# A change to a kernel

A Trainium2 kernel in Tile. Each change is traced through the code before it is run; then its result is given, and at the end why.

## The inputs

From the reference program:

~~~python
D_MODEL = 1024
BATCH = 1
SEQ = 512
DEPTH = 2
N_Q_HEADS = 8
N_KV_HEADS = 2
HEAD_DIM = 64
Q_GROUP = N_Q_HEADS // N_KV_HEADS
WINDOW = 128
BLOCK = 128
ROPE_THETA = 500000.0
ROT_DIM = HEAD_DIM // 4
ATTN_WIDTH = N_Q_HEADS * HEAD_DIM
KV_WIDTH = N_KV_HEADS * HEAD_DIM
NEG_INF = -1e30
CONV_WIDTH = D_MODEL // 2
CONV_K = 3
SSM_WIDTH = D_MODEL // 2
SSM_GROUP = 16
SSM_GROUPS = SSM_WIDTH // SSM_GROUP
SSM_STATE = 64
DT_MIN = 1e-3
DT_MAX = 1e-1
N_BRANCH = 3
GATE_WIDTH = N_BRANCH * D_MODEL
FFN_HIDDEN = -(-8 * D_MODEL // (3 * 256)) * 256
NORM_EPS = 1e-6
IN_SIZES = (ATTN_WIDTH, KV_WIDTH, KV_WIDTH, CONV_WIDTH, CONV_WIDTH, CONV_WIDTH, SSM_WIDTH, GATE_WIDTH)
IN_COLS = sum(IN_SIZES)
IN_SPLITS = tuple(int(v) for v in np.cumsum(IN_SIZES)[:-1])
kernel_name = "hybrid_gated_swa_conv_s5_block"
~~~

The reference program's inputs, by name, type and shape:

~~~text
x: float32 [1, 512, 1024]
norm_mix: float32 [2, 1024]
w_in: float32 [2, 1024, 5888]
b_gate: float32 [2, 3072]
attn_sinks: float32 [2, 8]
w_attn_o: float32 [2, 512, 1024]
conv_w: float32 [2, 3, 512]
w_conv_o: float32 [2, 512, 1024]
ssm_a_re: float32 [2, 32, 64]
ssm_a_im: float32 [2, 32, 64]
ssm_b_re: float32 [2, 32, 64, 16]
ssm_b_im: float32 [2, 32, 64, 16]
ssm_c_re: float32 [2, 32, 16, 64]
ssm_c_im: float32 [2, 32, 16, 64]
ssm_d: float32 [2, 512]
ssm_log_dt: float32 [2, 32]
w_ssm_glu: float32 [2, 512, 512]
w_ssm_o: float32 [2, 512, 1024]
w_mix_o: float32 [2, 1024, 1024]
norm_ffn: float32 [2, 1024]
w_ffn_in: float32 [2, 1024, 5632]
w_ffn_out: float32 [2, 2816, 1024]
norm_final: float32 [1024]
~~~

## The kernel

This version passes the check below. Parts that the changes do not touch are left out, as marked.

~~~python
from contextlib import ExitStack
import numpy as np
import concourse.bass as bass
import concourse.tile as tile
from concourse import mybir
from concourse._compat import with_exitstack
F32 = mybir.dt.float32
F32R = mybir.dt.float32r
I32 = mybir.dt.int32
AF = mybir.ActivationFunctionType
ALU = mybir.AluOpType
PSUM = bass.MemoryType.PSUM
P = 128
D = 1024
S = 512
DEPTH = 2
KT = D // P
NH = 8
NKV = 2
HD = 64
NB = S // P
ROT = 16
HALF = ROT // 2
THETA = 500000.0
CW = 512
GRP = 16
NSTATE = 64
TJ = 4
NCK = S // TJ
FFN = 2816
EPS = 1e-6
SSM_AT = [
# ... lines 33 to 37 left out
TAB_AT = [(0, 3), (20, 21)]
ATT_AT, ATT_LAG = (0, 1, 3, 5, 7), 4
FGROUPS = [(0, 6), (6, 12), (12, 18), (18, 22)]
NPLAIN = 5
NF = FFN // P
HS = S // 2
OFF_K, OFF_V, OFF_CB, OFF_CC, OFF_CX, OFF_U, OFF_G = 512, 640, 768, 1280, 1792, 2304, 2816
V_NM, V_NF, V_BG, V_CW, V_SD, V_SK, V_LEN = 0, 8, 16, 40, 52, 56, 64
V_FIN = DEPTH * V_LEN
V_ALL = V_FIN + 8
@with_exitstack
def hybrid_kernel(ctx, tc, xin, wst, wsp, vec, ssp, ssb, sbt, cst, out):
    nc = tc.nc
    V, A, T = nc.vector, nc.scalar, nc.tensor
    cp = ctx.enter_context(tc.tile_pool(name="cp", bufs=1))
    wp = ctx.enter_context(tc.tile_pool(name="wp", bufs=3))
    up = ctx.enter_context(tc.tile_pool(name="up", bufs=1))
    sp = ctx.enter_context(tc.tile_pool(name="sp", bufs=2))
    ps = ctx.enter_context(tc.tile_pool(name="ps", bufs=1, space=PSUM))
    dr = ctx.enter_context(tc.tile_pool(name="dr", bufs=1, space=bass.MemoryType.DRAM))
    NU2 = 62
    NHI, NLO, NRAW, AHEAD = 5, 5, 5, 2
    def u2(shape, dt=F32, name="u2"):
        return up.tile(shape, dt, tag="u2", bufs=NU2, name=name)
    def mmps(shape, name):
        return ps.tile(shape, F32, tag="mm", bufs=4, name=name)
    def auxps(shape, name):
        return ps.tile(shape, F32, tag="aux", bufs=4, name=name)
    def small(shape, name, dt=F32, bufs=2):
        return sp.tile(shape, dt, tag=name, bufs=bufs, name=name)
    vecs = cp.tile([P, V_ALL], F32, name="vecs")
    csts = cp.tile([P, 4 * P + NB * ROT + 2 * GRP], F32, name="csts")
    mask = csts[:, 0 : 3 * P]
    ident = csts[:, 3 * P : 4 * P]
    rope = csts[:, 4 * P : 4 * P + NB * ROT].rearrange("p (n two e) -> p n two e", n=NB, two=2)
    same_h = csts[:, 4 * P + NB * ROT :].rearrange("p (g h) -> p g h", g=2)
    ones = cp.tile([P, P], F32, name="ones")
    nc.gpsimd.memset(ones, 1.0)
    A.activation(small([P, 1], "warm"), ones[:, 0:1], AF.Square)
    pwarm = mmps([P, P], "pwarm")
    for _ in range(9):
        T.matmul(pwarm, ones, ones, start=True, stop=True)
    items = []
    def plan(*sizes):
        for n in sizes:
            items.append((plan.chunks, n))
            plan.chunks += 1
    plan.chunks = 0
    pairs = 0
    for l in range(DEPTH):
        plan(*[1024] * 22)
        for b in range(3):
            plan(*([1024] * KT + [S] * 12 if b == 2 else [1024] * 2 + [S, 1024] * 6 + [S] * 2))
        plan(*[1024] * KT)
        for f0, f1 in FGROUPS:
            for f in range(f0, f1):
                if f < NPLAIN:
                    plan(1024, 1024)
                else:
                    items.append((pairs, None))
                    pairs += 1
            per = 8 // (f1 - f0)
            plan(*[per * (f1 - f0) * P] * (8 // per))
    plan(1024)
    ready = []
    loaded = [0]
    raws = []
    def wraw(name="raw", dt=F32):
        return wp.tile([P, 1024], dt, tag="raw", bufs=NRAW, name=name)
    def whi(name="whi", dt=F32R):
        return wp.tile([P, 1024], dt, tag="whi", bufs=NHI, name=name)
    def wlo(name="wlo", dt=F32R):
        return wp.tile([P, 1024], dt, tag="wlo", bufs=NLO, name=name)
    def fetch_chunk(queue=nc.sync, parts=1):
        i, n = items[loaded[0]]
        loaded[0] += 1
        if n is None:
            r1, r2, r4 = wraw("r1"), wraw("r2"), u2([P, S], F32, "r4")
            queue.dma_start(r2, wsp[i, :, 1024:2048])
            queue.dma_start(r1, wsp[i, :, 0:1024])
            nc.gpsimd.dma_start(r2, wsp[i, :, 2048:3072], accum_op=ALU.add)
            queue.dma_start(r4, wsp[i, :, 2048 : 2048 + S])
            raws.append((r1, r2, r4))
            return None
        raw = wraw()
        n //= parts
        cuts = [slice(j * n, (j + 1) * n) for j in range(parts)]
        for c in cuts:
            dma = queue.dma_start(raw[:, c], wst[i, :, c])
        raws.append((raw, cuts))
        return dma
    def lo_of(lo, raw, hi):
        V.tensor_tensor(out=lo, in0=raw, in1=hi.bitcast(F32), op=ALU.subtract)
        return lo
    def item_steps():
        if not raws:
            fetch_chunk()
        got = raws.pop(0)
        if len(got) == 2:
            raw, cuts = got
            hi, lo = whi(), wlo()
            for c in cuts:
                A.copy(hi[:, c], raw[:, c])
                yield
                lo_of(lo[:, c], raw[:, c], hi[:, c])
                yield
            ready.append((hi, lo))
            return
        r1, r2, r4 = got
        a, b = slice(0, S), slice(S, 2 * S)
        h1 = whi("h1")
        A.copy(h1, r1)
        r3 = wraw("r3")
        V.tensor_tensor(out=r3[:, a], in0=r2[:, a], in1=r1[:, a], op=ALU.add)
        V.tensor_tensor(out=r3[:, b], in0=r3[:, a], in1=r1[:, b], op=ALU.add)
        yield
        h2 = whi("h2")
        A.copy(h2, r2)
        p1 = (h1, lo_of(wlo("l1"), r1, h1))
        yield
        h3 = whi("h3")
        A.copy(h3, r3)
        p2 = (h2, lo_of(wlo("l2"), r2, h2))
        yield
        h4 = u2([P, S], F32R, "h4")
        A.copy(h4, r4)
        p3 = (h3, lo_of(wlo("l3"), r3, h3))
        yield
        p4 = (h4, lo_of(u2([P, S], F32R, "l4"), r4, h4))
        part = lambda p, c: (p[0][:, c], p[1][:, c])
        ready.append(
            dict(a11=part(p1, a), a12=part(p1, b), s1=part(p2, a), s3=part(p2, b),
                 s2=part(p3, a), s4=part(p3, b), a22=part(p4, a))
        )
    def load_chunk():
        for _ in item_steps():
            pass
    def next_is_pair(n=0):
        i = loaded[0] - len(raws) + n
        return i < len(items) and items[i][1] is None
    def chunk():
        while len(ready) <= AHEAD and (raws or loaded[0] < len(items)) and not next_is_pair():
            load_chunk()
        if not ready:
            load_chunk()
        return ready.pop(0)
    def mm3(o, w, x, start, stop, more=False):
        (wh, wl), (xh, xl) = w, x
        for i, (a, b) in enumerate(((wh, xh), (wh, xl), (wl, xh))):
            T.matmul(o, a, b, start=start and i == 0, stop=stop and i == 2, skip_group_check=more)
    def gemm(o, w, kcols, xs):
        n = len(xs)
        for k in range(n):
            c = kcols(k)
            mm3(o, (w[0][:, c], w[1][:, c]), xs[k], k == 0, k == n - 1)
    def split(src, scale, shape=(P, S), hi=None, lo=None, on_v=False):
        if hi is None:
            hi, lo = u2(list(shape), F32R, "hi"), u2(list(shape), F32R, "lo")
        if scale is None:
            A.copy(hi, src)
            V.tensor_tensor(out=lo, in0=src, in1=hi.bitcast(F32), op=ALU.subtract)
        else:
            if on_v:
                V.tensor_scalar(out=hi, in0=src, scalar1=scale, scalar2=None, op0=ALU.mult)
            else:
                A.activation(hi, src, AF.Copy, scale=scale)
            V.scalar_tensor_tensor(
                out=lo, in0=src, scalar=scale, in1=hi.bitcast(F32), op0=ALU.mult, op1=ALU.subtract
            )
        return hi, lo
    def norm_accumulate(x, ssum, n=S):
        sq = u2([P, n], F32, "sq")
        A.activation(sq, x, AF.Square)
        if ssum is None:
            return sq
        V.tensor_tensor(out=ssum, in0=ssum, in1=sq, op=ALU.add)
        return ssum
    def norm_steps(ssum, got, n=NB, bank=auxps):
        pm = bank([P, n], "pm")
        parts = ssum if isinstance(ssum, list) else [ssum]
        for i in range(n):
            for j, part in enumerate(parts):
                T.matmul(
                    pm[:, i : i + 1], part[:, i * P : (i + 1) * P], ones[:, 0:1],
                    start=j == 0, stop=j == len(parts) - 1,
                )
        ms = small([P, n], "n_ms")
# ... lines 225 to 241 left out
        for i in range(n):
            T.transpose(pr[:, i * P : (i + 1) * P], y[:, i : i + 1].to_broadcast([P, P]), ident)
        got += [y, pr]
        yield
    def broadcast_of(pr, want_r2=False):
        rb = u2([P, S], F32, "rb")
        A.copy(rb, pr)
        r2 = None
        if want_r2:
            r2 = u2([P, S], F32, "r2")
            V.tensor_tensor(out=r2, in0=rb, in1=rb, op=ALU.mult)
        return rb, r2
    def vcol(l, base, i):
        return vecs[:, l * V_LEN + base + i : l * V_LEN + base + i + 1]
    def ts(out, in0, s1, s2, o0, o1=None):
        if s2 is None:
            V.tensor_scalar(out=out, in0=in0, scalar1=s1, scalar2=None, op0=o0)
        else:
            V.tensor_scalar(out=out, in0=in0, scalar1=s1, scalar2=s2, op0=o0, op1=o1)
        return out
    def tt(out, a, b, op):
        V.tensor_tensor(out=out, in0=a, in1=b, op=op)
        return out
    def stt(out, a, s, b, o0, o1):
        V.scalar_tensor_tensor(out=out, in0=a, scalar=s, in1=b, op0=o0, op1=o1)
        return out
    KC = lambda k: slice(k * P, (k + 1) * P)
    PARTS = [(g2, j) for g2 in range(2) for j in range(TJ)]
    def rows_of_part(g2, j):
        return slice((g2 * TJ + j) * GRP, (g2 * TJ + j + 1) * GRP)
    xt = [u2([P, S], F32, "x") for _ in range(KT)]
    fetch_chunk(nc.scalar, 2)
    for k in range(KT):
        nc.sync.dma_start(xt[k], xin[:, k])
        if k == 0:
            nc.sync.dma_start(vecs, vec)
        if k == 3:
            fetch_chunk()
    xg = []
    first = item_steps()
    with tc.manual_schedule(engines={mybir.EngineType.DVE, mybir.EngineType.Activation}):
        for k in range(KT):
            if k == 4:
                load_chunk()
                third = fetch_chunk()
            if k < 2:
                next(first)
            xg.append(split(xt[k], vcol(0, V_NM, k), on_v=k < 4))
            if k < 2:
                next(first)
            if k == 1:
                next(first, None)
    with tc.issue_after(third.ins):
        nc.sync.dma_start(csts, cst)
    def u_products(ssum):
        pus, got = [auxps([P, S], "pu") for _ in range(4)], []
        norm = norm_steps(ssum, got, bank=mmps)
        for kk in range(4):
            w = chunk()
            for k2 in range(2):
                k = 2 * kk + k2
                for o in range(4):
                    c = slice(k2 * S + o * P, k2 * S + (o + 1) * P)
                    mm3(pus[o], (w[0][:, c], w[1][:, c]), xg[k], k == 0, k == KT - 1)
                if k == 5:
                    next(norm)
        return pus, norm, got
    def u_evacuated(pus, norm, got):
        next(norm)
        rb, r2 = broadcast_of(got[1], True)
        uts = []
        for o in range(4):
            if o % 2 == 0:
                both = whi("uts", F32).rearrange("p (o q c) -> p o q c", o=2, q=4)
            u = u2([P, TJ, NCK], F32, "uperm")
            tt(
                u.rearrange("p j c -> p c j"), pus[o].rearrange("p (c j) -> p c j", j=TJ),
                rb.rearrange("p (c j) -> p c j", j=TJ), ALU.mult,
            )
            ut = both[:, o % 2]
            for g2, jr in PARTS:
                (nc.sync if o == 3 else nc.gpsimd).dma_start(ut[rows_of_part(g2, jr)], u[g2::2, TJ - 1 - jr])
            uts.append(ut)
        return uts, got[0], rb, r2
    def q_products(pq, ws, kks, ns):
        for kk in kks:
            for n in ns:
                for k in (2 * kk, 2 * kk + 1):
                    c = slice((k % 2) * S, (k % 2) * S + S)
                    mm3(
                        pq[n], [xg[k][i][:, n * P : (n + 1) * P] for i in range(2)],
                        [ws[kk][i][:, c] for i in range(2)], k == 0, k == KT - 1,
                    )
    def first_products(ssum):
        u = u_products(ssum)
        pq, ws = [mmps([P, S], "pqb") for _ in range(NB - 1)], [chunk()]
        q_products(pq, ws, [0], range(NB - 1))
        u = u_evacuated(*u)
        ws.append(chunk())
        q_products(pq, ws, [1], range(NB - 1))
        pq.append(mmps([P, S], "pqb"))
        q_products(pq, ws, [0, 1], [NB - 1])
        return u + ((pq, ws),)
    load_chunk()
    ssum = None
    for k in range(KT):
        ssum = norm_accumulate(xt[k], ssum)
    uts, rcol, rb, r2, qprod = first_products(ssum)
    NQ = 16
    LQ = DEPTH * NQ
    sspt = cp.tile([P, 3, LQ], F32, name="sspt")
    with tc.issue_after(third.ins):
        nc.sync.dma_start(sspt, ssp)
    hb = cp.tile([P, DEPTH, 24], F32, name="hb")
    sink8 = cp.tile([P, DEPTH, NH], F32, name="sink8")
    for l in range(DEPTH):
# ... lines 358 to 360 left out
    def tiny(dt=F32, shape=(P, LQ)):
        _n[0] += 1
        return cp.tile(list(shape), dt, name=f"ssm_c{_n[0]}")
    def tmp(dt=F32, shape=(P, LQ)):
        return sp.tile(list(shape), dt, tag="ssm_tmp", bufs=8, name="ssm_tmp")
    MAGIC = 12582912.0
    def round_of(x, factor):
        k = tmp()
        ts(k, x, factor, MAGIC, ALU.mult, ALU.add)
        k2 = tmp()
        ts(k2, k, MAGIC, None, ALU.subtract)
        return k2
    def exp_of(x0):
# ... lines 374 to 383 left out
        ei = sp.tile([P, LQ], I32, tag="ssm_ei", bufs=1, name="ssm_ei")
# ... lines 385 to 401 left out
        def poly(n0):
            cs = [(-1) ** i / fact[2 * i + n0] for i in range(7)]
            p = ts(tmp(), h2, cs[6], None, ALU.mult)
            for i in range(5, 0, -1):
                p = stt(tmp(), p, cs[i], h2, ALU.add, ALU.mult)
            return p, cs[0]
# ... lines 408 to 412 left out
    def double_angle(c, s):
        s2 = stt(tiny(), s, 2.0, c, ALU.mult, ALU.mult)
        t = tt(tmp(), s, s, ALU.mult)
        c2 = ts(tiny(), t, -2.0, 1.0, ALU.mult, ALU.add)
        return c2, s2
# ... lines 418 to 421 left out
    pw = cp.tile([P, 2, TJ + 1, LQ], F32, name="pw")
# ... lines 423 to 426 left out
    for lo_, hi_, by in ((2, 3, 1), (3, 5, 2)):
        n = hi_ - lo_
        dst = [pw[:, i, lo_:hi_] for i in range(2)]
        src = [pw[:, i, lo_ - by : hi_ - by] for i in range(2)]
        m = [pw[:, i, by : by + 1].to_broadcast([P, n, LQ]) for i in range(2)]
        t1 = sp.tile([P, 4, LQ], F32, tag="pw_t1", bufs=1, name="pw_t1")
        t2 = sp.tile([P, 4, LQ], F32, tag="pw_t2", bufs=1, name="pw_t2")
# ... lines 434 to 455 left out
    cph, sph = c1_, s1_
    r4 = er
    for _ in range(2):
        cph, sph = double_angle(cph, sph)
        r4 = tt(tiny(), r4, r4, ALU.mult)
    pf = cp.tile([P, 2, TJ, LQ], F32, name="pf")
    fb = [f.unsqueeze(1).to_broadcast([P, TJ, LQ]) for f in (f_re, f_im)]
    p1 = [pw[:, i, 1 : TJ + 1] for i in range(2)]
    t1 = sp.tile([P, TJ, LQ], F32, tag="pw_t1", bufs=1, name="pw_t1")
    t2 = sp.tile([P, TJ, LQ], F32, tag="pw_t2", bufs=1, name="pw_t2")
# ... lines 466 to 474 left out
    pfs = cp.tile([P, 2, P], F32, name="pfs")
    A.copy(pfs, pft)
    pfd = dr.tile([TJ, DEPTH, NQ, 2, 2, NSTATE], F32, name="pfd")
    nc.sync.dma_start(pfd.rearrange("j l q i g s -> (j l q) (i g s)"), pfs.rearrange("p i n -> p (i n)"))
    bd = cp.tile([P, 2, NQ, 2, GRP], F32, name="bd")
    nc.gpsimd.memset(bd, 0.0)
    kpad = cp.tile([P, 2, 2 * TJ - 1, GRP], F32, name="kpad")
    nc.gpsimd.memset(kpad, 0.0)
    def cplx(o_re, o_im, a, b, t1, t2):
        tt(t1, a[0], b[0], ALU.mult)
        tt(t2, a[1], b[1], ALU.mult)
        tt(o_re, t1, t2, ALU.subtract)
        tt(t1, a[0], b[1], ALU.mult)
        tt(t2, a[1], b[0], ALU.mult)
        tt(o_im, t1, t2, ALU.add)
    def cplx_apart(o, a, b, shape, neg_im=False):
        t = u2([P, 2] + shape[1:], F32, "apt")
        t1, t2 = t[:, 0], t[:, 1]
        for i in range(2):
            tt(t1, a[0], b[i], ALU.mult)
            tt(t2, a[1], b[1 - i], ALU.mult)
            for g2 in range(2):
                rows = slice(g2 * 64, g2 * 64 + 64)
                if i == 0:
                    tt(o[0][rows, :, g2], t1[rows], t2[rows], ALU.subtract)
                elif neg_im:
                    stt(o[1][rows, :, g2], t1[rows], -1.0, t2[rows], ALU.mult, ALU.subtract)
                else:
                    tt(o[1][rows, :, g2], t1[rows], t2[rows], ALU.add)
    def ssm_params(l, store):
        qs = slice(l * NQ, (l + 1) * NQ)
        b_c = wraw("b_c").rearrange("p (i q h) -> p i q h", i=4, q=NQ)
        with tc.issue_after(third.ins):
            nc.sync.dma_start(b_c, ssb[:, l])
        fb = [f[:, qs].unsqueeze(2).to_broadcast([P, NQ, GRP]) for f in (f_re, f_im)]
        cplx_apart([bd[:, 0], bd[:, 1]], [b_c[:, 0], b_c[:, 1]], fb, [P, NQ, GRP])
        store.append(b_c)
    def ssm_tables(l, half, store):
        nq = NQ // 2
        qs = slice(l * NQ + half * nq, l * NQ + (half + 1) * nq)
        tc_, tn_ = (wlo("tab", F32).rearrange("p (q c) -> p q c", q=nq) for _ in range(2))
        store.append((tc_, tn_))
        V.memset(tc_[:, :, 0:1], 1.0)
        V.memset(tn_[:, :, 0:1], 0.0)
        c, s = cph[:, qs], sph[:, qs]
        n = 1
        while n < NCK:
            t1 = u2([P, nq, NCK // 2], F32, "tabt")[:, :, :n]
            t2 = u2([P, nq, NCK // 2], F32, "tabt")[:, :, :n]
            ang = [v.unsqueeze(2).to_broadcast([P, nq, n]) for v in (c, s)]
            cplx(tc_[:, :, n : 2 * n], tn_[:, :, n : 2 * n], [tc_[:, :, :n], tn_[:, :, :n]], ang, t1, t2)
            n *= 2
            if n < NCK:
                s2, c2, t = small([P, nq], "ph_s"), small([P, nq], "ph_c"), small([P, nq], "ph_t")
                stt(s2, s, 2.0, c, ALU.mult, ALU.mult)
                tt(t, s, s, ALU.mult)
                ts(c2, t, -2.0, 1.0, ALU.mult, ALU.add)
                c, s = c2, s2
            if n == NCK // 2:
                yield
        yield
    def ssm_octet(l, o, ut, store, yso):
        b_c = store[0]
        bt, pt = u2([P, 2, 4, NSTATE], F32, "bt"), u2([P, 4, 2, NSTATE], F32, "pt")
        nc.sync.dma_start(bt, sbt[:, l, :, 4 * o : 4 * o + 4])
        for g2, j in PARTS:
            nc.sync.dma_start(
                pt[rows_of_part(g2, j)],
                pfd[j, l, 4 * o : 4 * o + 4, :, g2].unsqueeze(0).to_broadcast([GRP, 4, 2, NSTATE]),
            )
        qs = slice(4 * o, 4 * o + 4)
        q0 = l * NQ + 4 * o
        shape = [P, 4, TJ, GRP]
        apart = [P, 4, 2, TJ, GRP]
        flat = lambda x, q: x[:, q].rearrange("p g j h -> p (g j h)")
        def powers(j0):
            return [
                pw[:, i, j0 : j0 + TJ, q0 : q0 + 4].rearrange("p j q -> p q j").unsqueeze(3).to_broadcast(shape)
                for i in range(2)
            ]
        cl = [u2(apart, F32, "cl") for _ in range(2)]
        vt = [u2([P, 4, 2, NSTATE], F32, "vt") for _ in range(2)]
        for t in cl + vt:
            nc.gpsimd.memset(t, 0.0)
        cplx_apart(
            cl, [b_c[:, 2 + i, qs].unsqueeze(2).to_broadcast(shape) for i in range(2)], powers(0), shape, neg_im=True
        )
        yield
        cplx_apart(vt, [bt[:, i] for i in range(2)], [pt[:, :, i] for i in range(2)], [P, 4, NSTATE])
        yield
        pk = auxps([P, 2, TJ, GRP], "pk")
        for i in range(2):
            for q in range(4):
                T.matmul(
                    pk.rearrange("p g j h -> p (g j h)")[32 * q : 32 * q + 32],
                    bd[:, i, 4 * o + q].rearrange("p g h -> p (g h)"), flat(cl[i], q), start=i == 0, stop=i == 1,
                )
        stt(kpad[:, :, TJ - 1], same_h, vcol(l, V_SD, o), pk[:, :, 0], ALU.mult, ALU.add)
        A.copy(kpad[:, :, TJ:], pk[:, :, 1:])
        kd = dr.tile([2, GRP, 4, 2, (2 * TJ - 1) * GRP], F32, tag="kd", bufs=2, name="kd")
        nc.gpsimd.dma_start(
            kd.rearrange("g h q e n -> q (g h) (e n)"), kpad.rearrange("p g j h -> p (g j h)")
        )
        mt = u2([P, 4, 2, TJ * GRP], F32, "mt")
        for g2, jr in PARTS:
            nc.gpsimd.dma_start(
                mt[rows_of_part(g2, jr)],
                kd[g2, :, :, :, jr * GRP : (jr + TJ) * GRP],
            )
        yield
        pv = [auxps([P, 4, NCK], "pvv") for _ in range(2)]
        for i in range(2):
            for q in range(4):
                T.matmul(pv[i][:, q], vt[i][:, q].rearrange("p g s -> p (g s)"), ut[:, q], start=True, stop=True)
        tab = store[1 + o // 2]
        qt = slice((o % 2) * 4, (o % 2) * 4 + 4)
        tcs = [tab[i][:, qt] for i in range(2)]
        s4 = lambda name: u2([P, 4, NCK], F32, name)
        rt, w, t1, t2 = s4("s_r"), s4("s_w"), s4("s_t"), s4("s_t")
        A.copy(rt, r4[:, q0 : q0 + 4].unsqueeze(2).to_broadcast([P, 4, NCK]))
        V.memset(rt[:, :, 0:1], 0.0)
        z = [s4("s_z"), s4("s_z")]
        f2 = lambda x: x.rearrange("p q c -> p (q c)")
        for i in range(2):
            tt(t1, pv[i], tcs[0], ALU.mult)
            tt(t2, pv[1 - i], tcs[1], ALU.mult)
            tt(w, t1, t2, ALU.subtract if i else ALU.add)
            V.tensor_tensor_scan(
                out=f2(z[i]), data0=f2(rt), data1=f2(w), initial=0.0, op0=ALU.mult, op1=ALU.add
# ... lines 604 to 606 left out
        yield
        py = auxps([P, 4, NCK], "py")
        yj = u2([P, 4, NCK], F32, "yj")
        for q in range(4):
            T.matmul(py[:, q], mt[:, q].rearrange("p g n -> p (g n)"), ut[:, q], start=True, stop=False)
            for i in range(2):
                T.matmul(
                    py[:, q, 1:NCK], flat(cl[i], q), xs[i][:, q, 0 : NCK - 1], start=False, stop=(i == 1),
                )
        A.copy(yj, py)
        yd = u2([P, S], F32, "yd")
        for g2, j in PARTS:
            nc.gpsimd.dma_start(yd[g2::2, j * NCK : (j + 1) * NCK], yj[rows_of_part(g2, j)])
        yield
        y2 = u2([P, S], F32, "y2")
        A.activation(y2, yd, AF.Square)
        ts(y2, y2, 0.044715, 1.0, ALU.mult, ALU.add)
        tt(y2, y2, yd, ALU.mult)
        A.activation(y2, y2, AF.Tanh, scale=float(np.sqrt(2.0 / np.pi)))
        stt(yd, y2, 1.0, yd, ALU.add, ALU.mult)
        yield
        yso[o] = (yd, split(yd, 0.5))
        yield
    def ssm_layer(l, uts, yso):
        store = []
        ssm_params(l, store)
        yield
        octets = [ssm_octet(l, o, uts[o], store, yso) for o in range(4)]
        tabs = [ssm_tables(l, half, store) for half in range(2)]
        for t in range(max(SSM_AT[3]) + 1):
            for half in range(2):
                if t in TAB_AT[half]:
                    next(tabs[half])
            for o in range(4):
                if t in SSM_AT[o]:
                    next(octets[o])
            yield
    def turn(t_, n, nh):
# ... lines 645 to 656 left out
    def q_rows(n, pq):
        q = u2([P, NH, HD], F32, "qr")
        A.activation(q, pq.rearrange("p (h d) -> p h d", d=HD), AF.Copy, scale=rcol[:, n : n + 1])
        return turn(q, n, NH)
    def kv_rows(n, pkv, vs):
        k_ = u2([P, 2 * NKV, HD], F32, "kr")
        r = rcol[:, n : n + 1]
        kin = pkv[:, 0:P].rearrange("p (h d) -> p h d", d=HD)
        for dup in range(2):
            A.activation(k_.rearrange("p (h two) d -> p h two d", two=2)[:, :, dup], kin, AF.Copy, scale=r)
        A.activation(vs[:, n], pkv[:, P : 2 * P], AF.Copy, scale=r)
        return turn(k_, n, 2 * NKV)
    def attention(l, n, qkf, vs, kt, ot):
        pq = auxps([P, 4, P], "pq")
        for j in range(4):
            T.transpose(pq[:, j], qkf[0][:, j * P : (j + 1) * P], ident)
        qt = split(pq, None, shape=(P, 4, P))
        pk = auxps([P, NKV, P], "pkt")
        for j in range(NKV):
            T.transpose(pk[:, j], qkf[1][:, j * P : (j + 1) * P], ident)
        toks = slice(n * P, (n + 1) * P)
        ko = slice((n % 2) * P, (n % 2) * P + P)
        split(pk, None, hi=kt[0][:, :, ko], lo=kt[1][:, :, ko])
        keys = slice(0, P) if n == 0 else slice(0, 2 * P)
        msk = mask[:, (n % 2) * P : (n % 2) * P + 256]
        yield
        def scores(k):
# ... lines 684 to 708 left out
            for h in range(4):
                s_ = st[h // 2][:, h % 2, keys]
                A.activation(s_, s_, AF.Exp, scale=0.125, bias=nm[:, h : h + 1], accum_out=rs[:, h : h + 1])
            tt(rs, rs, es, ALU.add)
            V.reciprocal(rs, rs)
            for h in range(4):
                s_ = st[h // 2][:, h % 2, keys]
                A.activation(s_, s_, AF.Copy, scale=rs[:, h : h + 1])
            return st
        def turned(st):
            pts = []
            for kb in range(1 if n == 0 else 2):
                pT = auxps([P, 4, P], "pT")
                for h in range(4):
                    T.transpose(pT[:, h], st[h // 2][:, h % 2, kb * P : (kb + 1) * P], ident)
                pt = u2([P, 4, P], F32, "pt")
                A.copy(pt, pT)
                pts.append(pt)
            return pts
        def values(k, pts):
            po = auxps([P, 2, P], "po")
            for kb, pt in enumerate(pts):
                v = vs[:, n if kb == n % 2 else n - 1, k * HD : (k + 1) * HD]
                for par in range(2):
                    T.matmul(
                        po[64 * par : 64 * par + 64], v, pt[:, 2 * par : 2 * par + 2],
                        start=kb == 0, stop=kb == len(pts) - 1,
                    )
            for j in range(2):
                split(po[:, j], None, hi=ot[2 * k + j][0][:, toks], lo=ot[2 * k + j][1][:, toks])
        st0 = scores(0)
        yield
# ... lines 741 to 748 left out
    for l in range(DEPTH):
        if l > 0:
            uts, rcol, rb, r2, qprod = first_products(ssum)
        yso = [None] * 4
        side = [ssm_layer(l, uts, yso)]
        def aside():
            for g in list(side):
                if next(g, "end") == "end":
                    side.remove(g)
        def run(units):
            for _ in units:
                aside()
        pq, ws = qprod
        for kk in (2, 3):
            ws.append(chunk())
            q_products(pq, ws, [kk], range(NB))
            for _ in range(2):
                aside()
        qrs = [q_rows(n, pq[n]) for n in range(NB)]
        wkv = [chunk(), chunk()]
        vs = u2([P, NB, P], F32, "vs")
        kt = [t[:, i] for t in [wraw("kt", F32R).rearrange("p (i v n) -> p i v n", i=2, v=NKV)] for i in range(2)]
        ot = [(u2([P, S], F32R, "oth"), u2([P, S], F32R, "otl")) for _ in range(4)]
        blocks = []
        for n in range(NB):
            pkv = auxps([P, 256], "pkv")
            for k in range(KT):
                c = slice((k % 4) * 256, (k % 4) * 256 + 256)
                mm3(
                    pkv, [xg[k][i][:, n * P : (n + 1) * P] for i in range(2)],
                    [wkv[k // 4][i][:, c] for i in range(2)], k == 0, k == KT - 1,
                )
            blocks.append(attention(l, n, [qrs[n], kv_rows(n, pkv, vs)], vs, kt, ot))
        def attention_layer():
            for t in range(3 * ATT_LAG + ATT_AT[-1] + 1):
                for n in range(NB):
                    if t - ATT_LAG * n in ATT_AT:
                        next(blocks[n])
                yield
        cv = []
        def conv_units():
            for m in range(4):
# ... lines 791 to 798 left out
                z = u2([P, S], F32, "cz")
                tt(z, pc[0], r2, ALU.mult)
                tt(z, pc[1], z, ALU.mult)
                y = u2([P, S], F32, "cy")
                A.activation(y, z, AF.Copy, scale=vcol(l, V_CW, 2 * 4 + m))
                stt(y[:, 1:], z[:, : S - 1], vcol(l, V_CW, 4 + m), y[:, 1:], ALU.mult, ALU.add)
                stt(y[:, 2:], z[:, : S - 2], vcol(l, V_CW, m), y[:, 2:], ALU.mult, ALU.add)
# ... lines 806 to 811 left out
        def gate(b, m):
            pg = mmps([P, S], "pg")
            gemm(pg, chunk(), KC, xg)
            g = u2([P, S], F32, "g")
            tt(g, pg, rb, ALU.mult)
            A.activation(g, g, AF.Tanh, scale=0.5, bias=hb[:, l, b * 8 + m : b * 8 + m + 1])
            return g
        def project(b, m, op, g):
            py = mmps([P, S], "py")
            gemm(py, chunk(), KC, op)
            if merged[m] is None:
                merged[m] = u2([P, S], F32, "merged")
                stt(merged[m], g, 1.0, py, ALU.add, ALU.mult)
                return
            gv, pv = g, py
            if b == 2:
                gv = g.rearrange("p (c j) -> p c j", j=TJ)
                pv = py.rearrange("p (j c) -> p c j", j=TJ)
            stt(gv, gv, 1.0, pv, ALU.add, ALU.mult)
            tt(merged[m], merged[m], g, ALU.add)
            if b == 2:
                mg[m] = split(merged[m], 0.5)
        def branch_units(b, op):
            before = None
            for m in range(KT + 1):
                g = gate(b, m) if m < KT else None
                if before is not None:
                    project(b, m - 1, op, before)
                    yield
                before = g
        g2 = []
        def gate_units():
            for m in range(KT):
                g2.append(gate(2, m))
                yield
# ... lines 847 to 864 left out
        for m in range(KT):
# ... lines 866 to 868 left out
            xo = u2([P, S], F32, "xres")
            nc.sync.dma_start(xo, (xin if l == 0 else xspill)[:, m])
            tt(xo, xo, px, ALU.add)
            xres.append(xo)
# ... lines 873 to 877 left out
        if not last_layer:
            xspill = dr.tile([P, KT, S], F32, name="xspill")
        xg, ssum = [], None
        ops = []
        def halves_steps():
            for j in range(KT // 2):
# ... lines 884 to 894 left out
                first = u2([P, 2, HS], F32R, "b11")
                A.copy(first[:, 0], b11)
                tt(first[:, 1], b11, first[:, 0].bitcast(F32), ALU.subtract)
                parts = []
                for t in (h2.rearrange("p (a c) -> p a c", a=2), t12, t34):
                    hi, lo = split(t, None, shape=(P, 2, HS))
                    parts += [(hi[:, i], lo[:, i]) for i in range(2)]
                    yield
                b21_, b22_, t1, t2, t3, t4 = parts
                ops.append(dict(b11=(first[:, 0], first[:, 1]), b21=b21_, b22=b22_, t1=t1, t2=t2, t3=t3, t4=t4))
                yield
        def hidden(ga, ub, hid):
            tt(ga, ga, ub, ALU.mult)
            hid.append(split(ga, None))
        def plain_tile(f, hid):
            pg, pu = mmps([P, S], "pfg"), mmps([P, S], "pfu")
            for p_ in (pg, pu):
                w = chunk()
                gemm(p_, w, KC, xg2)
                if f == 0:
                    next(norm2)
                yield
            if f == 0:
                nonlocal_rb.append(broadcast_of(rs_[1])[0])
            r = nonlocal_rb[0]
            ga, ub = u2([P, S], F32, "ga"), u2([P, S], F32, "ub")
            tt(ga, pg, r, ALU.mult)
            A.activation(ga, ga, AF.Silu)
            tt(ub, pu, r, ALU.mult)
            hidden(ga, ub, hid)
            yield
        def pair_tile(hid, beside):
            if not ready:
                load_chunk()
            w = ready.pop(0)
            pb, pc, pd = mmps([P, HS], "pb"), mmps([P, HS], "pc"), auxps([P, 2, HS], "pd")
            ga, ub = u2([P, 2, HS], F32, "ga"), u2([P, 2, HS], F32, "ub")
            def product(o, a, b, start=True):
                n = len(ops)
                for k in range(n):
                    c = KC(k)
                    mm3(o, (w[a][0][:, c], w[a][1][:, c]), ops[k][b], start and k == 0, k == n - 1, more=not start)
                for g in list(beside):
                    if next(g, "end") == "end":
                        beside.remove(g)
            product(pb, "a11", "b11")
            A.copy(ga[:, 0], pb)
            product(pd[:, 0], "a12", "b21")
            product(pd[:, 1], "s1", "t1")
            A.copy(ub[:, 1], pd[:, 1])
            product(pb, "s2", "t2", start=False)
            A.copy(ga[:, 1], pb)
            product(pc, "a22", "t4")
            A.copy(ub[:, 0], pc)
            product(pd[:, 1], "s4", "b22", start=False)
            product(pb, "s3", "t3", start=False)
            def evacuated():
                flat = lambda x: x.rearrange("p a c -> p (a c)")
                tt(ga, ga, pd, ALU.add)
                A.activation(ga, ga, AF.Silu)
                yield
                stt(ub, pb.unsqueeze(1).to_broadcast([P, 2, HS]), -1.0, ub, ALU.mult, ALU.subtract)
                yield
                hidden(flat(ga), flat(ub), hid)
                yield
            return evacuated()
        nonlocal_rb = []
        beside = []
        for gi, (f0, f1) in enumerate(FGROUPS):
            hid = []
            for f in range(f0, f1):
                if f < NPLAIN:
                    for _ in plain_tile(f, hid):
                        if f == 0 and nonlocal_rb:
                            rb2 = nonlocal_rb[0]
                            prep = halves_steps()
                        elif f > 0:
                            for _ in range(3):
                                next(prep, None)
                    continue
                if f == NPLAIN:
                    for _ in prep:
                        pass
                if not ready:
                    load_chunk()
                if next_is_pair() and f + 1 < f1:
                    beside.append(item_steps())
                ev = pair_tile(hid, beside)
                for g in beside:
                    for _ in g:
                        pass
                beside = [ev]
            for g in beside:
                for _ in g:
                    pass
            beside = []
            nk = f1 - f0
            last = gi == len(FGROUPS) - 1
            per = 8 // nk
            wos = []
            def ffn_out(m, toks, ssum):
# ... lines 996 to 1002 left out
                tt(xm, xm, px, ALU.add)
                if not last:
                    return None
                if not last_layer:
                    nc.sync.dma_start(xspill[:, m], xm)
                    xg.append(split(xm, vcol(l + 1, V_NM, m)))
                if last_layer and toks.start and m == 0:
                    return [ssum, norm_accumulate(xm, None, toks.stop - toks.start)]
                return norm_accumulate(xm, ssum, toks.stop - toks.start)
            if not (last and last_layer):
                for m in range(KT):
                    if m % per == 0:
# ... lines 1015 to 1023 left out
            def outputs(toks, r, on_v):
                pr = r[1]
                rb = u2([P, S // 2], F32, "rbo")
                A.copy(rb, pr)
                for m in list(range(2 * on_v, KT, 2)) + list(range(0, 2 * on_v, 2)):
                    y = u2([P, 2, S // 2], F32, "yout")
                    for j in range(2):
                        g = vecs[:, V_FIN + m + j : V_FIN + m + j + 1]
                        if m < 2 * on_v:
                            stt(y[:, j], xres[m + j][:, toks], g, pr, ALU.mult, ALU.mult)
                        else:
                            A.activation(y[:, j], xres[m + j][:, toks], AF.Copy, scale=g)
                            nc.gpsimd.tensor_tensor(out=y[:, j], in0=y[:, j], in1=rb, op=ALU.mult)
                    nc.sync.dma_start(out[:, m : m + 2, toks], y)
            norm0 = norm_steps(ssum, rs_[0], NB // 2)
            ssum = None
# ... lines 1040 to 1049 left out
def _perm():
    o = np.arange(4)[:, None, None]
    h = np.arange(GRP)[None, :, None]
    g = np.arange(8)[None, None, :]
    return ((8 * o + g) * GRP + h).reshape(-1)
def _pkc(w, c0, c1):
    k = w.shape[0] // P
    return w[:, c0:c1].reshape(k, P, c1 - c0).transpose(1, 0, 2).reshape(P, -1)
def _tiles(i, l, f):
    w = i["w_ffn_in"][l]
    return [_pkc(w, c + f * P, c + (f + 1) * P) for c in (0, FFN)]
def _pairs(i):
    st = np.zeros((DEPTH * (NF - NPLAIN), P, 3072), np.float32)
    for n in range(st.shape[0]):
        g, u = _tiles(i, n // (NF - NPLAIN), NPLAIN + n % (NF - NPLAIN))
        (a11, a12), (a21, a22) = ((w[:, :S], w[:, S:]) for w in (g, u))
        st[n] = np.concatenate([a11, a12, a21, a11, a22, a21], 1)
    return st
# ... lines 1068 to 1097 left out
        for f0, f1 in FGROUPS:
# ... lines 1099 to 1109 left out
def _layout(i):
# ... lines 1111 to 1144 left out
    own, before = (np.where(ok, 0.0, -8e30).astype(np.float32) for ok in (kj <= q, kj > q))
# ... lines 1146 to 1150 left out
    same = np.tile(np.eye(2 * GRP, dtype=np.float32), (4, 1))
    a["cst"] = np.concatenate([mask, np.eye(P, dtype=np.float32), rope, same], 1)
    return a
def kernel(**inputs):
# ... lines 1155 to 1158 left out
    args = [
        nc.dram_tensor(n, arrays[n].shape, F32, kind="ExternalInput").ap()
        for n in ("xin", "wst", "wsp", "vec", "ssp", "ssb", "sbt", "cst")
    ]
    args.append(nc.dram_tensor("out", (P, KT, S), F32, kind="ExternalOutput").ap())
# ... lines 1164 to 1169 left out
~~~

## The check

Each version is built for the chip and then run in the instruction-level simulator with its race detector on. The run must end, and the outputs must be finite and agree with the reference within bounds. A version can fail by a data race, a semaphore race, a deadlock, NaN or inf, wrong values, a read of memory that it has not written, or a refusal by the build. The simulator fills memory that was never written with NaN and refuses most reads of bytes that still belong to an earlier tile. Tile gives a tile its slot at its first write; tiles of one tag take their slots in the order in which the code first writes them, while other ready work may be reordered; a deadlock over slots is found when the kernel is built.

## Change 1, to the kernel above

~~~diff
--- before.py
+++ after.py
@@ -55,8 +55,9 @@
     sp = ctx.enter_context(tc.tile_pool(name="sp", bufs=2))
     ps = ctx.enter_context(tc.tile_pool(name="ps", bufs=1, space=PSUM))
     dr = ctx.enter_context(tc.tile_pool(name="dr", bufs=1, space=bass.MemoryType.DRAM))
-    NU2 = 62
-    NHI, NLO, NRAW, AHEAD = 5, 5, 5, 2
+    NU2 = 60
+    NHI, NLO, NRAW = 6, 5, 5
+    EARLY, AHEAD, FETCHED = 6, 48, 2
     def u2(shape, dt=F32, name="u2"):
         return up.tile(shape, dt, tag="u2", bufs=NU2, name=name)
     def mmps(shape, name):
@@ -112,12 +113,17 @@
         i, n = items[loaded[0]]
         loaded[0] += 1
         if n is None:
-            r1, r2, r4 = wraw("r1"), wraw("r2"), u2([P, S], F32, "r4")
-            queue.dma_start(r2, wsp[i, :, 1024:2048])
-            queue.dma_start(r1, wsp[i, :, 0:1024])
+            r1, r2, h4 = wraw("r1"), wraw("r2"), u2([P, S], F32R, "h4")
+            nc.sync.dma_start(r2, wsp[i, :, 1024:2048])
+            nc.gpsimd.dma_start(h4, wsp[i, :, 2048 : 2048 + S])
             nc.gpsimd.dma_start(r2, wsp[i, :, 2048:3072], accum_op=ALU.add)
-            queue.dma_start(r4, wsp[i, :, 2048 : 2048 + S])
-            raws.append((r1, r2, r4))
+            nc.sync.dma_start(r1, wsp[i, :, 0:1024])
+            raws.append((i, r1, r2, h4))
+            return None
+        if loaded[0] > EARLY:
+            hi = whi()
+            nc.gpsimd.dma_start(hi[:, :n], wst[i, :, :n])
+            raws.append((i, n, hi))
             return None
         raw = wraw()
         n //= parts
@@ -129,8 +135,13 @@
     def lo_of(lo, raw, hi):
         V.tensor_tensor(out=lo, in0=raw, in1=hi.bitcast(F32), op=ALU.subtract)
         return lo
+    def rest_of(lo, hi, src):
+        A.activation(lo, hi.bitcast(F32), AF.Copy, scale=-1.0)
+        nc.gpsimd.dma_start(lo, src, accum_op=ALU.add)
+        return lo
+    fetched = [0]
     def item_steps():
-        if not raws:
+        while len(raws) <= fetched[0] and loaded[0] < len(items):
             fetch_chunk()
         got = raws.pop(0)
         if len(got) == 2:
@@ -141,14 +152,24 @@
                 yield
                 lo_of(lo[:, c], raw[:, c], hi[:, c])
                 yield
-            ready.append((hi, lo))
+            ready.append((cuts[-1].stop * 3 // P, (hi, lo)))
             return
-        r1, r2, r4 = got
+        if len(got) == 3:
+            i, n, hi = got
+            lo = wlo()
+            rest_of(lo[:, :n], hi[:, :n], wst[i, :, :n])
+            ready.append((n * 3 // P, (hi, lo)))
+            yield
+            return
+        i, r1, r2, h4 = got
         a, b = slice(0, S), slice(S, 2 * S)
+        p4 = (h4, rest_of(u2([P, S], F32R, "l4"), h4, wsp[i, :, 2048 : 2048 + S]))
+        yield
         h1 = whi("h1")
         A.copy(h1, r1)
         r3 = wraw("r3")
         V.tensor_tensor(out=r3[:, a], in0=r2[:, a], in1=r1[:, a], op=ALU.add)
+        yield
         V.tensor_tensor(out=r3[:, b], in0=r3[:, a], in1=r1[:, b], op=ALU.add)
         yield
         h2 = whi("h2")
@@ -159,28 +180,32 @@
         A.copy(h3, r3)
         p2 = (h2, lo_of(wlo("l2"), r2, h2))
         yield
-        h4 = u2([P, S], F32R, "h4")
-        A.copy(h4, r4)
         p3 = (h3, lo_of(wlo("l3"), r3, h3))
-        yield
-        p4 = (h4, lo_of(u2([P, S], F32R, "l4"), r4, h4))
         part = lambda p, c: (p[0][:, c], p[1][:, c])
-        ready.append(
+        ready.append((44,
             dict(a11=part(p1, a), a12=part(p1, b), s1=part(p2, a), s3=part(p2, b),
                  s2=part(p3, a), s4=part(p3, b), a22=part(p4, a))
-        )
+        ))
+        yield
     def load_chunk():
         for _ in item_steps():
             pass
-    def next_is_pair(n=0):
-        i = loaded[0] - len(raws) + n
-        return i < len(items) and items[i][1] is None
+    feeding = []
+    def feed(steps=1000):
+        while steps and sum(n for n, _ in ready) < AHEAD and (feeding or raws or loaded[0] < len(items)):
+            if not feeding:
+                feeding.append(item_steps())
+            if next(feeding[0], "end") == "end":
+                feeding.pop()
+            steps -= 1
+    def take():
+        while not ready:
+            feed(1)
+        return ready.pop(0)[1]
     def chunk():
-        while len(ready) <= AHEAD and (raws or loaded[0] < len(items)) and not next_is_pair():
-            load_chunk()
-        if not ready:
-            load_chunk()
-        return ready.pop(0)
+        w = take()
+        feed()
+        return w
     def mm3(o, w, x, start, stop, more=False):
         (wh, wl), (xh, xl) = w, x
         for i, (a, b) in enumerate(((wh, xh), (wh, xl), (wl, xh))):
@@ -312,7 +337,7 @@
         uts = []
         for o in range(4):
             if o % 2 == 0:
-                both = whi("uts", F32).rearrange("p (o q c) -> p o q c", o=2, q=4)
+                both = wraw("uts").rearrange("p (o q c) -> p o q c", o=2, q=4)
             u = u2([P, TJ, NCK], F32, "uperm")
             tt(
                 u.rearrange("p j c -> p c j"), pus[o].rearrange("p (c j) -> p c j", j=TJ),
@@ -320,7 +345,7 @@
             )
             ut = both[:, o % 2]
             for g2, jr in PARTS:
-                (nc.sync if o == 3 else nc.gpsimd).dma_start(ut[rows_of_part(g2, jr)], u[g2::2, TJ - 1 - jr])
+                nc.sync.dma_start(ut[rows_of_part(g2, jr)], u[g2::2, TJ - 1 - jr])
             uts.append(ut)
         return uts, got[0], rb, r2
     def q_products(pq, ws, kks, ns):
@@ -342,7 +367,7 @@
         pq.append(mmps([P, S], "pqb"))
         q_products(pq, ws, [0, 1], [NB - 1])
         return u + ((pq, ws),)
-    load_chunk()
+    fetched[0] = FETCHED
     ssum = None
     for k in range(KT):
         ssum = norm_accumulate(xt[k], ssum)
@@ -512,7 +537,7 @@
     def ssm_tables(l, half, store):
         nq = NQ // 2
         qs = slice(l * NQ + half * nq, l * NQ + (half + 1) * nq)
-        tc_, tn_ = (wlo("tab", F32).rearrange("p (q c) -> p q c", q=nq) for _ in range(2))
+        tc_, tn_ = (wraw("tab").rearrange("p (q c) -> p q c", q=nq) for _ in range(2))
         store.append((tc_, tn_))
         V.memset(tc_[:, :, 0:1], 1.0)
         V.memset(tn_[:, :, 0:1], 0.0)
@@ -572,12 +597,12 @@
         stt(kpad[:, :, TJ - 1], same_h, vcol(l, V_SD, o), pk[:, :, 0], ALU.mult, ALU.add)
         A.copy(kpad[:, :, TJ:], pk[:, :, 1:])
         kd = dr.tile([2, GRP, 4, 2, (2 * TJ - 1) * GRP], F32, tag="kd", bufs=2, name="kd")
-        nc.gpsimd.dma_start(
+        nc.sync.dma_start(
             kd.rearrange("g h q e n -> q (g h) (e n)"), kpad.rearrange("p g j h -> p (g j h)")
         )
         mt = u2([P, 4, 2, TJ * GRP], F32, "mt")
         for g2, jr in PARTS:
-            nc.gpsimd.dma_start(
+            nc.sync.dma_start(
                 mt[rows_of_part(g2, jr)],
                 kd[g2, :, :, :, jr * GRP : (jr + TJ) * GRP],
             )
@@ -616,7 +641,7 @@
         A.copy(yj, py)
         yd = u2([P, S], F32, "yd")
         for g2, j in PARTS:
-            nc.gpsimd.dma_start(yd[g2::2, j * NCK : (j + 1) * NCK], yj[rows_of_part(g2, j)])
+            nc.sync.dma_start(yd[g2::2, j * NCK : (j + 1) * NCK], yj[rows_of_part(g2, j)])
         yield
         y2 = u2([P, S], F32, "y2")
         A.activation(y2, yd, AF.Square)
@@ -767,7 +792,7 @@
         qrs = [q_rows(n, pq[n]) for n in range(NB)]
         wkv = [chunk(), chunk()]
         vs = u2([P, NB, P], F32, "vs")
-        kt = [t[:, i] for t in [wraw("kt", F32R).rearrange("p (i v n) -> p i v n", i=2, v=NKV)] for i in range(2)]
+        kt = [u2([P, NKV, 2 * P], F32R, f"kt{i}") for i in range(2)]
         ot = [(u2([P, S], F32R, "oth"), u2([P, S], F32R, "otl")) for _ in range(4)]
         blocks = []
         for n in range(NB):
@@ -924,9 +949,7 @@
             hidden(ga, ub, hid)
             yield
         def pair_tile(hid, beside):
-            if not ready:
-                load_chunk()
-            w = ready.pop(0)
+            w = take()
             pb, pc, pd = mmps([P, HS], "pb"), mmps([P, HS], "pc"), auxps([P, 2, HS], "pd")
             ga, ub = u2([P, 2, HS], F32, "ga"), u2([P, 2, HS], F32, "ub")
             def product(o, a, b, start=True):
@@ -937,6 +960,7 @@
                 for g in list(beside):
                     if next(g, "end") == "end":
                         beside.remove(g)
+                feed(2)
             product(pb, "a11", "b11")
             A.copy(ga[:, 0], pb)
             product(pd[:, 0], "a12", "b21")
@@ -975,10 +999,6 @@
                 if f == NPLAIN:
                     for _ in prep:
                         pass
-                if not ready:
-                    load_chunk()
-                if next_is_pair() and f + 1 < f1:
-                    beside.append(item_steps())
                 ev = pair_tile(hid, beside)
                 for g in beside:
                     for _ in g:
~~~

### Trace

1. The hunks, in order.
 - Constants: NU2 62 to 60; NHI 5 to 6; NLO and NRAW stay 5; AHEAD becomes 48; EARLY=6 and FETCHED=2 are new.
 - `fetch_chunk`: a pair fetches r1, r2 (tag raw) and h4 (u2, F32R). A chunk past EARLY fetches straight into a `whi` tile from gpsimd.
 - `rest_of`, `fetched`, and the `while len(raws) <= fetched[0]` loop.
 - `item_steps`: a three-field branch for direct chunks; pair steps rearranged; `ready` holds (weight, operand).
 - `feed`/`take`/`chunk` replace `next_is_pair`.
 - uts move from whi to raw and their DMAs to sync; `load_chunk()` before the first products becomes `fetched[0] = FETCHED`.
 - tabs move from wlo to raw; the kd, mt and yd DMAs move to sync; kt moves from raw to two u2 tiles.
 - `pair_tile` uses `take()` and `feed(2)`; the outer loop loses its `beside` prefetch.

2. Legality of the new DMAs. `nc.gpsimd.dma_start(hi[:, :n], wst[i, :, :n])` goes from F32 to F32R. The Trainium skill's DMA page says a float32r destination always casts and that casting belongs to the gpsimd path; this one is on gpsimd. `rest_of` accumulates into an F32R lo, also on gpsimd, where accumulation is allowed. That page does not say whether one DMA may cast and accumulate together, so a small build risk remains. The pair's r1 and r2 loads are F32 to F32 on sync, with the accumulate into r2 on gpsimd.

3. Values. `A.activation(lo, hi.bitcast(F32), AF.Copy, scale=-1.0)` puts -hi in lo, then the DMA adds src, so lo = src - hi. The source columns are the ones hi came from: wst[i, :, :n] for chunks and wsp 2048 to 2560 for h4. The accumulate reads lo after the activation writes it, a dependency Tile tracks. For r2, the load of 1024:2048 comes before the add of 2048:3072 on the same tile, also tracked. The part names p1 to p4 map as before: s2 and s4 from p3, a22 from p4.

4. Early items. With EARLY=6, `loaded[0] > EARLY` is tested after the increment, so items 0 to 5 take the raw path and item 6 is the first direct one. `first = item_steps()` runs while `fetched[0]` is 0; raws holds items 0 and 1, so the loop does not fetch. At k=4 `load_chunk()` pops item 1 and `third = fetch_chunk()` fetches item 2, returning `dma` because 3 > 6 is false. `third.ins` therefore exists.

5. Tag whi with ordinary chunks. A 1024 chunk weighs 1024*3//128 = 24, so feed stops at two ready. Raws stays at two between items. With ws[0] held the hi count is 1 + 2 + 2 = 5; after ws[1] it is 6, which equals NHI. For S-wide chunks the weight is 12, so four may be ready: 4 + 2 + 1 in hand = 7. Does the seventh close a cycle? It waits for the chunk in hand, whose matmuls need only that chunk's own earlier hi and lo. They can be scheduled while the gpsimd DMA waits, so this closes. For lo, 4 ready + 1 = 5 fits NLO.

6. Tag raw during the SSM. uts take 2, b_c 1, and the first tables 2, so 5 slots are held. The second pair of tables comes at t=20. Their slots come from the first uts and first tables, read by octets 0 and 1, neither of which reads the second tables (`store[1 + o // 2]`). SSM_AT is left out, so the step of the last read is not visible, but no printed dependency runs back to the second tables.

7. Tag raw during the pairs. Are five slots enough when `fetched[0]` is 2? FGROUPS (6, 12) gives six consecutive pair items, f = 6 to 11, all `(pairs, None)`. When the generator for pair 6 starts, its first act is `while len(raws) <= fetched[0] and loaded[0] < len(items): fetch_chunk()`. Two items remain from before, pairs 6 and 7; len 2 <= 2, so pair 8 is fetched, and only then does `got = raws.pop(0)` run.

8. First writes of tag raw, in code order:
 - r2 of pair 6, slot 1; r1 of pair 6, slot 2.
 - r2 of pair 7, slot 3; r1 of pair 7, slot 4.
 - r2 of pair 8, slot 5; r1 of pair 8, the sixth tile.
 - r3 of pair 6, the seventh, first written by `V.tensor_tensor(out=r3[:, a], in0=r2[:, a], in1=r1[:, a], op=ALU.add)`.
 Older raw tiles, at best, are all free by then, so five is the most available.

9. What can free a slot for r1 of pair 8? r1 and r2 of pair 6 are both inputs of the r3 write, so neither is released before it. Pair 7's tiles are released only after pair 7's r3, which is later still. r2 of pair 8 is later again. The r3 write of pair 6 is of the same tag and comes after r1 of pair 8 in the code, so it cannot take a slot first. Hence r1(8) waits for release of r1(6) or r2(6), which waits for r3(6), which waits behind r1(8). That is a closed cycle.

10. Could reordering or a smaller depth avoid it? Other ready work may move, but first writes of one tag keep code order. `feed` holds at most one generator in `feeding`, and the fetch loop always precedes the pop, so depth is three at the pop. In the old code, `if not raws: fetch_chunk()` gave r1, r2, r3 = 3 slots. With a lookahead of one the need would be 4 + 1 = 5, exactly NRAW; at two it is 6 + 1 = 7. For pair 5 the raws behind it are w_out chunks in whi, so only r1, r2, r3 are needed and that trip passes.

11. Remaining places. kt becomes two u2 tiles of 2*256 = 512 elements, within a u2 slot. Space: whi gains 4 KiB per partition and u2 loses 2 slots of 2 KiB, a net of zero. The DMAs moved to sync (kd write, mt read) are ordered by tracked dependencies.

12. Weighing. The raw-tag cycle in pairs 6 to 8 rests on printed lines and holds on every schedule; it should be found at the build. The cast-with-accumulate DMA is only a possible refusal. The forecast is a deadlock over the slots of tag raw.

Verdict before the run: it deadlocks (chance of passing: 6 in 100).

### Result

The version deadlocked.

~~~text
DeadlockException: Deadlock detected!
Tile ph_s_8050 (needed by I-8053, InstTensorScalarPtr from kernel.py::291) is waiting for a slot of tag 'ph_s' (without tag= or offset=, a tile's tag is its name) of pool 'sp' (bufs=2); all of that tag's slots are held by ph_s_8022, ph_s_8036.
Tile ph_c_8051 (needed by I-8055, InstTensorScalarPtr from kernel.py::285) is waiting for a slot of tag 'ph_c' (without tag= or offset=, a tile's tag is its name) of pool 'sp' (bufs=2); all of that tag's slots are held by ph_c_8023, ph_c_8037.
Tile r1_5038 (needed by I-5044, InstDMACopy from kernel.py::120) is waiting for a slot of tag 'raw' of pool 'wp' (bufs=5); all of that tag's slots are held by r1_4978, r1_5008, r2_4979, r2_5009, r2_5039.
If the tiles on a line above must be live at the same time, raise bufs= for their tag or give some of them another tag.
  line 1184, in kernel: with tile.TileContext(nc, schedule_with_timeline_sim=True) as tc:
~~~

## Trying a fix

Steps 7 to 10 found it: r1_5038 is the third pair's r1, and the five holders are both earlier pairs' r1 and r2 plus r2_5039. The ph_s and ph_c lines likely follow from layer 1 tables queued behind it. Lookahead must fit NRAW=5, so FETCHED becomes 1.

~~~diff
--- before.py
+++ after.py
@@ -58,5 +58,5 @@
     NU2 = 60
     NHI, NLO, NRAW = 6, 5, 5
-    EARLY, AHEAD, FETCHED = 6, 48, 2
+    EARLY, AHEAD, FETCHED = 6, 48, 1
     def u2(shape, dt=F32, name="u2"):
         return up.tile(shape, dt, tag="u2", bufs=NU2, name=name)
~~~

Two pairs hold four raw tiles and r3 takes the fifth. The next pair's loads wait only for readers of the previous pair, which sit earlier in the code. Each wait for whi or wlo also points to older operands, and less lookahead lowers the u2 load. Left-out u2 holders, layer 1, and the cast together with accumulation remain as risks; the build did get past tracing, so a pass is more likely than not. Chance of passing: 76 in 100.

The patched version passed the check.

The run confirms that one fetched item beyond the current one fits tag `raw`, and that with this lookahead no other slot fault or refusal remains in this check (the patched version was not run on a chip). The patch cures the fault for the check. It gives up the second fetched item for direct chunks too, which have no `raw` tile.

## Why change 1 failed

The rule that decides the case is stated with the check: tiles of one tag are first written in the order in which the code writes them, so a later `r3` cannot take a slot ahead of an earlier load that waits. Before the change, `if not raws: fetch_chunk()` kept these lines safe: a pair was fetched only when none waited, and it needed three `raw` tiles.

On a chip. The build stops while the instructions are being ordered, so no program exists and nothing reaches a chip.

The trace in hindsight. Steps 7 to 10 decided it, and the count in step 10 for a lookahead of one is the one that the patched version meets. Step 6 rested on the left-out `SSM_AT` and said so. The doubt in step 2, a gpsimd DMA that accumulates into an F32R tile, is settled for the build and the simulator: the patched version still has it and passed. That version also keeps the `whi` and `wlo` sizes, the tables in `raw` and `kt` in `u2`, so steps 5, 6 and 11 raise nothing that stopped it, though step 5 counted with one more fetched item. The trace did not foresee the `ph_s` and `ph_c` lines of the message.

To carry over. When a change deepens a prefetch counted in items, take the run of consecutive items that needs the most slots, count the slots of every item fetched before the oldest is consumed, the oldest included, and add any same-tag tile, like `r3`, that must be written before the oldest is released.
